# A change to a kernel

A Trainium2 kernel in raw Bass. Each change is traced through the code before it is run; then its result is given, and at the end why.

## The inputs

From the reference program:

~~~python
D_MODEL = 1024
BATCH = 1
SEQ = 512
DEPTH = 1
PLE_DIM = 256
SB_HEADS = 8
SB_HEAD_DIM = 64
SB_BLOCK = 128
RET_HEADS = 8
RET_QK_DIM = 64
RET_V_DIM = 128
RET_CHUNK = 128
ROPE_BASE = 10000.0
D_FF = 2816
CONV_WIDTH = 3
EPS = 1e-6
SB_W = SB_HEADS * SB_HEAD_DIM
RET_QK_W = RET_HEADS * RET_QK_DIM
RET_V_W = RET_HEADS * RET_V_DIM
IN_SPLITS = (SB_W, SB_W, SB_W, RET_QK_W, RET_QK_W, RET_V_W, RET_V_W, D_MODEL, D_MODEL)
D_IN = SB_W * 3 + RET_QK_W * 2 + RET_V_W * 2 + D_MODEL * 2
kernel_name = "hybrid_stickbreak_retention_convglu_ple"
_drawn_inputs = setup_inputs
def setup_inputs(seed: int = 0) -> dict:
    key = jax.random.key(seed)
    ks = jax.random.split(key, 20)
    def nrm(k, shape, fan_in):
        return jax.random.normal(k, shape, jnp.float32) * (fan_in ** -0.5)
    def gain(k, shape):
        return 1.0 + 0.1 * jax.random.normal(k, shape, jnp.float32)
    L = DEPTH
    return {
        "x": jax.random.normal(ks[0], (BATCH, SEQ, D_MODEL), jnp.float32),
        "p": jax.random.normal(ks[1], (DEPTH, BATCH, SEQ, PLE_DIM), jnp.float32),
        "g_mix": gain(ks[2], (L, D_MODEL)),
        "w_in": nrm(ks[3], (L, D_MODEL, D_IN), D_MODEL),
        "sb_q_gain": gain(ks[4], (L, SB_HEADS, SB_HEAD_DIM)),
        "sb_k_gain": gain(ks[5], (L, SB_HEADS, SB_HEAD_DIM)),
        "ret_norm_gain": gain(ks[6], (L, RET_HEADS, RET_V_DIM)),
        "w_branch_sb": nrm(ks[7], (L, SB_W, D_MODEL), SB_W),
        "w_branch_ret": nrm(ks[8], (L, RET_V_W, D_MODEL), RET_V_W),
        "w_out": nrm(ks[9], (L, D_MODEL, D_MODEL), D_MODEL),
        "g_ffn": gain(ks[10], (L, D_MODEL)),
        "w_up": nrm(ks[11], (L, D_MODEL, 2 * D_FF), D_MODEL),
        "conv_w": nrm(ks[12], (L, CONV_WIDTH, D_FF), CONV_WIDTH),
        "conv_b": 0.02 * jax.random.normal(ks[13], (L, D_FF), jnp.float32),
        "w_down": nrm(ks[14], (L, D_FF, D_MODEL), D_FF),
        "g_ple": gain(ks[15], (L, D_MODEL)),
        "w_ple_gate": nrm(ks[16], (L, D_MODEL, D_MODEL), D_MODEL),
        "w_ple_proj": nrm(ks[17], (L, PLE_DIM, D_MODEL), PLE_DIM),
    }
def setup_inputs(seed=0):
    import zlib
    import numpy as np
    out = dict(_drawn_inputs(seed))
    spreads = {}
    factors = {'sb_q_gain': 3.773, 'sb_k_gain': 3.613, 'conv_b': 6.035, 'g_ple': 3.797}
    for name, (base, spread) in spreads.items():
        noise = np.random.default_rng([zlib.crc32(name.encode()), seed]).standard_normal(out[name].shape)
        drawn = base * np.exp(spread * noise) if base else spread * noise
        out[name] = __import__('jax').numpy.asarray(drawn.astype(out[name].dtype))
    for name, factor in factors.items():
        out[name] = (out[name] * factor).astype(out[name].dtype)
    return out
~~~

## The kernel

This version passes the check below. Parts that the changes do not touch are left out, as marked.

~~~python
from contextlib import ExitStack
import concourse.bass as bass
from concourse import mybir
F32 = mybir.dt.float32
F32R = mybir.dt.float32r
I32 = mybir.dt.int32
ALU = mybir.AluOpType
ACT = mybir.ActivationFunctionType
P = 128
SEQ = 512
D = 1024
KD = D // P
NT = SEQ // P
PAIRS = 4
# ... lines 15 to 23 left out
GATE0 = PAIRS * SLOTS
# ... lines 25 to 30 left out
PLET0 = DOWN0 + KD
T_H, T_YR, T_YS = 0, 8, 16
T_SBQ, T_SBK, T_SBV = 20, 21, 22
T_RQ, T_RK, T_RV = 23, 24, 25
T_AT = 27
T_YQ = 27
T_SQ = 31
T_FSQ = 30
T_SBE, T_RE = 14, 15
T_X0 = 8
T_M = 20
T_G = 8
T_P = 30
N_TILES = 32
A_X = 0
A_RAW, A_SQ, A_SQY, A_SWAP, A_Y = 0, 2, 3, 4, 5
A_FAC, A_COS, A_G, A_T = 9, 10, 12, 14
A_AT, A_CP = 14, 16
A_YE, A_YX = 16, 14
A_SG = (10, 14, 8)
A_RS, A_ACC, A_CONV, A_C, A_SQR, A_U = 8, 9, 10, 12, 13, 16
A_P = 14
A_S = (12, 5, 13, 6)
A_SNAP = 7
# ... lines 55 to 61 stand in the diff
G_MIX, G_FFN, G_PLE, G_RET, G_SBQ, G_SBK = 0, 8, 16, 24, 32, 36
N_GAIN = 40
def build(nc, xT, pT, w_in, w_a, w_b, w_out, w_up, w_down, w_pg, w_pp, g_mix, g_ffn, g_ple, g_ret, g_sbq, g_sbk,
          conv_w, conv_b, consts, decay, rope, outT):
    with ExitStack() as ctx:
        def sb(name, shape, dt):
            return ctx.enter_context(nc.sbuf_tensor(name, shape, dt))
        def sem(name):
            return ctx.enter_context(nc.semaphore(name))
        hi = sb("hi", [P, N_TILES, SEQ], F32R)
        lo = sb("lo", [P, N_TILES, SEQ], F32R)
        fs = sb("fs", [P, N_F32, SEQ], F32)
        fs_flat = fs[:, :, :].rearrange("p t n -> p (t n)")
        w_f = [sb(f"w_f{r}", [P, 8, P], F32) for r in range(RING)]
        hi_ring = sb("w_hi", [P, RING, 8, P], F32R)
        lo_ring = sb("w_lo", [P, RING, 8, P], F32R)
        w_hi = [hi_ring[:, r, :, :] for r in range(RING)]
        w_lo = [lo_ring[:, r, :, :] for r in range(RING)]
        cst = sb("cst", [P, N_CONST, P], F32)
        ones_r = sb("ones_r", [P, P], F32R)
        mrev = sb("mrev", [P, SEQ], F32)
        block_r = sb("block_r", [P, P], F32R)
        rfac = sb("rfac", [P, 1], F32)
        gain = sb("gain", [P, N_GAIN, 1], F32)
        cw = sb("cw", [P, 4, FB, 1], F32)
        eps = sb("eps", [P, 1], F32)
        eps_sq = sb("eps_sq", [P, 1], F32)
        bank = [ctx.enter_context(nc.psum_tensor(f"dense{b}", [P, SEQ], F32)) for b in range(3)]
        z = ctx.enter_context(nc.psum_tensor("z", [P, 2, SEQ], F32))
        aty = ctx.enter_context(nc.psum_tensor("aty", [P, 3, SEQ], F32))
        misc, ybank = aty[:, 0, :], aty[:, 2, :]
        s_wdma = [sem(f"s_wdma{r}") for r in range(RING)]
        s_whi, s_wlo, s_used = sem("s_whi"), sem("s_wlo"), sem("s_used")
        s_cst, s_gmix, s_gain, s_eps, s_cr = sem("s_cst"), sem("s_gmix"), sem("s_gain"), sem("s_eps"), sem("s_cr")
        s_x = [sem(f"s_x{i}") for i in range(4)]
        s_warm = sem("s_warm")
        s_xsq, s_xst, s_rope, s_dec = sem("s_xsq"), sem("s_xst"), sem("s_rope"), sem("s_dec")
        s_xhi, s_xlo, s_xacc = sem("s_xhi"), sem("s_xlo"), sem("s_xacc")
        s_half, s_halfm = sem("s_half"), sem("s_halfm")
        s_hd = sem("s_hd")
        s_xln, s_xrs, s_hf, s_hhi, s_h = sem("s_xln"), sem("s_xrs"), sem("s_hf"), sem("s_hhi"), sem("s_h")
        s_evac = sem("s_evac")
        s_raw_done = sem("s_raw_done")
        s_sq, s_stat, s_rs, s_nrm, s_nhi = sem("s_sq"), sem("s_stat"), sem("s_rs"), sem("s_nrm"), sem("s_nhi")
        s_sqhi, s_sqlo = sem("s_sqhi"), sem("s_sqlo")
        s_vt, s_vhi = sem("s_vt"), sem("s_vhi")
        s_swap, s_rmul, s_rot, s_rhi = sem("s_swap"), sem("s_rmul"), sem("s_rot"), sem("s_rhi")
        s_recip, s_fac = sem("s_recip"), sem("s_fac")
        s_misc = sem("s_misc")
        s_z, s_beta, s_f, s_scan, s_a = sem("s_z"), sem("s_beta"), sem("s_f"), sem("s_scan"), sem("s_a")
        s_tr, s_athi, s_atlo = sem("s_tr"), sem("s_athi"), sem("s_atlo")
        s_ysum, s_yshi, s_yslo = sem("s_ysum"), sem("s_yshi"), sem("s_yslo")
        s_ysraw, s_ysmove, s_ysadd = sem("s_ysraw"), sem("s_ysmove"), sem("s_ysadd")
        s_zr, s_zd, s_rahi, s_ralo, s_vr, s_yr = (sem("s_zr"), sem("s_zd"), sem("s_rahi"), sem("s_ralo"), sem("s_vr"),
                                                  sem("s_yr"))
        s_yraw, s_ysq, s_ystat, s_yrs = sem("s_yraw"), sem("s_ysq"), sem("s_ystat"), sem("s_yrs")
        s_yqhi, s_yqlo = sem("s_yqhi"), sem("s_yqlo")
        s_silu, s_yn, s_yf, s_yrhi, s_yrlo = sem("s_silu"), sem("s_yn"), sem("s_yf"), sem("s_yrhi"), sem("s_yrlo")
        s_gate, s_sig, s_madd, s_mhi, s_mlo = sem("s_gate"), sem("s_sig"), sem("s_madd"), sem("s_mhi"), sem("s_mlo")
        s_read = sem("s_read")
        s_hsum, s_tsum, s_thi, s_tlo = sem("s_hsum"), sem("s_tsum"), sem("s_thi"), sem("s_tlo")
        s_ssum, s_shi, s_form = sem("s_ssum"), sem("s_shi"), sem("s_form")
        s_prod, s_snap, s_comb = sem("s_prod"), sem("s_snap"), sem("s_comb")
        s_xt, s_rsq, s_rehi, s_relo, s_acc = sem("s_xt"), sem("s_rsq"), sem("s_rehi"), sem("s_relo"), sem("s_acc")
        s_rst, s_rln, s_rrs = sem("s_rst"), sem("s_rln"), sem("s_rrs")
        s_achi, s_aclo = sem("s_achi"), sem("s_aclo")
        s_w1hi, s_w1lo = sem("s_w1hi"), sem("s_w1lo")
        s_qdup, s_rdup, s_zero = sem("s_qdup"), sem("s_rdup"), sem("s_zero")
        s_fsq, s_fsqlo, s_xvar, s_fvar = sem("s_fsq"), sem("s_fsqlo"), sem("s_xvar"), sem("s_fvar")
        s_halo, s_c0, s_c1, s_c2, s_gelu = sem("s_halo"), sem("s_c0"), sem("s_c1"), sem("s_c2"), sem("s_gelu")
        s_g, s_ghi, s_glo = sem("s_g"), sem("s_ghi"), sem("s_glo")
        s_cw, s_p, s_phi, s_plo = sem("s_cw"), sem("s_p"), sem("s_phi"), sem("s_plo")
        s_pg, s_y, s_out = sem("s_pg"), sem("s_y"), sem("s_out")
        def x_squares(p):
            return (A_T, A_T + 2, A_G, A_T + 2)[p]
        def first_square(t):
            return fs[:, (A_RS, A_FAC)[t], :]
        def t_acc(n):
            return (T_SQ, T_G)[n - 1]
        def ple_place(m):
            return 2 * m - (1 if m == KD - 1 else 0), 2 * m + 1 + (1 if m == KD - 2 else 0)
        def ple_gate_row(m):
            return fs[:, A_U + (1 if m == KD - 1 else 0), :]
        def width(i):
            return SEQ - P * i
        def read(tile):
            return tile - (OUT0 - 17)
        def a_sq(j, t):
# ... lines 150 to 155 stand in the diff
            return P * (i + 1)
        def group(g):
            return ((3,), (2, 0), (1,))[g]
        def group_width(g):
            return (SEQ, SEQ, 2 * P)[g]
        def turned_from(g):
            return ((1, 2, 0, 3), (1, 2, 3, 0), (1, 0))[g]
        def turned_to(g):
            return ((slice(2, 5, 2), slice(8, 10)), (slice(1, 8, 2),), (slice(0, 7, 6),))[g]
        def atlo_of(j, kb):
            return 3 * j + (3, 3, 2, 1)[kb]
        def flat(t):
            return t[:, T_AT:T_AT + 5, :].rearrange("p t n -> p (t n)")
        def at_blocks(t):
            return flat(t).rearrange("p (h b c) -> p h b c", h=2, b=10)
        def at_row(t, hd, kb):
            first = 10 * hd + (5, 0, 3, 9)[kb]
            return flat(t)[:, first * P:first * P + width(kb)]
        def r_group(g):
            return ((0,), (1,), (2, 3))[g]
        def r_width(g):
            return (SEQ, 3 * P, 3 * P)[g]
        def r_pair(t, g):
            at = T_AT + 2 * (g % 2)
# ... lines 180 to 189 left out
        def other(hd):
# ... lines 191 to 195 left out
        def v_bank(j):
            return ybank if isinstance(j, int) else misc
# ... lines 198 to 225 left out
        block = ctx.enter_context(nc.Block())
        @block.sync
        def _(sp):
            def load(c, r, src, kt, first=False):
                if not first:
                    sp.wait_ge(s_wlo, c - 2)
                sp.dma_start(w_f[r][:, 0:kt, :], src).then_inc(s_wdma[r], 16)
            def load_x(i):
                sp.dma_start(fs[:, A_X + 2 * i:A_X + 2 * i + 2, :], xT[:, 2 * i:2 * i + 2, :]).then_inc(s_x[i], 16)
            load(0, 0, w_in[0], 8, first=True)
            for i in range(4):
                load_x(i)
            load(1, 1, w_in[1], 8, first=True)
            sp.dma_start(cst[:, :, :], consts).then_inc(s_cst, 16)
            load(2, 2, w_in[2], 8, first=True)
            sp.dma_start(fs[:, A_COS:A_COS + 2, :], rope[:, :, :]).then_inc(s_rope, 16)
            def load_fac(j):
                for hd in range(2):
                    sp.dma_start(fs[64 * hd:64 * hd + 64, A_FAC, :],
                                 decay[j][0, hd, :].partition_broadcast(64)).then_inc(s_dec, 16)
            for c in range(3, 8):
                load(c, c % RING, w_in[c], 8)
                if c == 6:
                    sp.wait_ge(s_stat, 2)
# ... lines 250 to 260 stand in the diff
                    sp.dma_start(by_head(hd)[other(hd), tile, :].bitcast(F32), by_head(hd)[own(hd), tile, :].bitcast(F32)).then_inc(done, 16)
            def double_rq(j):
                sp.wait_ge(s_rhi, 2 * j + 1)
                double(T_RQ, s_rdup)
            def double_sbq(j):
                sp.wait_ge(s_nhi, 2 * j + 1)
                double(T_SBQ, s_qdup)
# ... lines 268 to 279 stand in the diff
                    if s == 11:
                        double_sbq(j + 1)
                    pair_loads(j, s)
# ... lines 283 to 288 stand in the diff
            load(GATE0 + 3, 0, w_in[GATE0 + 3], 8)
            load(GATE0 + 4, 1, w_a[0], 4)
            load(GATE0 + 5, 2, w_b[0], 8)
            with sp.Fori(0, 2) as it:
                for mm in range(3):
                    c = MERGE0 + 12 * it + 4 * mm
                    m = 3 * it + (mm + 1)
                    load(c, (4 * mm) % RING, w_in[GATE0 + 2 + 2 * m], 8)
                    load(c + 1, (4 * mm + 1) % RING, w_in[GATE0 + 3 + 2 * m], 8)
                    load(c + 2, (4 * mm + 2) % RING, w_a[m], 4)
                    load(c + 3, (4 * mm + 3) % RING, w_b[m], 8)
            load(OUT0 - 2, 0, w_a[7], 4)
            load(OUT0 - 1, 1, w_b[7], 8)
            load(OUT0, OUT0 % RING, w_out[0], 8)
            with sp.Fori(0, 2) as it:
                for mm in range(3):
                    m = 3 * it + (mm + 1)
                    load(OUT0 + m, (OUT0 + 1 + mm) % RING, w_out[m], 8)
            load(OUT0 + 7, (OUT0 + 7) % RING, w_out[7], 8)
            load(UP0, UP0 % RING, w_up[0], 8)
            load(UP0 + 1, (UP0 + 1) % RING, w_up[1], 8)
            with sp.Fori(0, 7) as it:
                for q in range(6):
                    u = 6 * it + (2 + q)
                    load(UP0 + u, (UP0 + 2 + q) % RING, w_up[u], 8)
            with sp.Fori(0, KD) as m:
# ... lines 315 to 323 left out
            def store(m):
                sp.wait_ge(s_y, m + 1)
                sp.dma_start(outT[m], fs[:, A_X + m, :]).then_inc(s_out, 16)
            for m in range(KD - 2):
                load_pg(m)
                load_pp(m)
                if m >= 4:
                    store(m - 4)
            load_pg(6)
            load_pg(7)
            store(2)
            load_pp(6)
            load_pp(7)
            for m in range(3, KD - 2):
                store(m)
            sp.wait_ge(s_y, KD)
            sp.dma_start(outT[KD - 2], fs[:, A_X + KD - 2, :]).then_inc(s_out, 16)
            for half in range(2):
                cols = slice(half * SEQ // 2, (half + 1) * SEQ // 2)
                sp.wait_ge(s_y, KD + 1 + half)
                sp.dma_start(outT[KD - 1][:, cols], fs[:, A_X + KD - 1, cols]).then_inc(s_out, 16)
            sp.wait_ge(s_out, 16 * (KD + 1))
        @block.gpsimd
        def _(pool):
            for col, src, n in ((G_SBQ, g_sbq, 4), (G_SBK, g_sbk, 4), (G_RET, g_ret, 8), (G_FFN, g_ffn, 8),
                                (G_PLE, g_ple, 8)):
                pool.dma_start(gain[:, col:col + n, 0], src).then_inc(s_gain, 16)
            pool.dma_start(cw[:, 0:3, :, 0], conv_w).then_inc(s_cw, 16)
# ... lines 352 to 358 stand in the diff
        def _(pe):
            mm = nc.tensor.matmul
            def split3(out, w1, w0, x1, x0, start, stop, skip=False):
                mm(out, w1, x1, start=start, stop=False, skip_group_check=skip)
                mm(out, w1, x0, start=False, stop=False, skip_group_check=skip)
                return mm(out, w0, x1, start=False, stop=stop, skip_group_check=skip)
            def chunk(c, r, b, kt, tile0, hooks=None, k_first=0, last=True, before=None, halved=False, used=1):
                if halved:
                    pe.wait_ge(s_w1lo, 1)
                else:
                    pe.wait_ge(s_wlo, c + 1)
                out = bank[b][:, :]
                for k in range(kt):
                    if before and k in before:
                        pe.wait_ge(*before[k])
                    ins = split3(out, w_hi[r][:, k, :], w_lo[r][:, k, :], hi[:, tile0 + k, :],
                                 lo[:, tile0 + k, :], start=(k_first + k == 0), stop=(last and k == kt - 1))
                    if k == kt - 1:
                        ins.then_inc(s_used, used)
                    if hooks and k in hooks:
                        hooks[k]()
            def stat(w, src, done):
                return mm(misc, cst[:, w, :], fs[:, src, :], start=True, stop=True).then_inc(done, 1)
            def stat_qk(j, t, free):
# ... lines 383 to 422 left out
            def sb_scores(j, g):
                if g == 0:
                    pe.wait_ge(s_raw_done, RAWS * j + 2)
                    if not isinstance(j, int):
# ... lines 427 to 431 left out
                for i in group(g):
                    if isinstance(j, int):
                        ins = heads_scores(i, T_SBQ, T_SBK, slice(0, keys(i)), at)
                    else:
                        ins = stacked_scores(i, slice(0, keys(i)), at, T_SBK, T_SBE, T_SBQ)
                    at += keys(i)
                ins.then_inc(s_z, 1)
            def sb_turn(j, g):
                if g == 0:
                    if not isinstance(j, int):
# ... lines 442 to 445 left out
                pe.wait_ge(s_a, 3 * j + g + 1)
                for hd in range(2):
                    for to, kb in enumerate(turned_from(g)):
                        ins = nc.tensor.transpose(aty[:, hd, to * P:(to + 1) * P],
                                                  fs[:, A_AT + hd, kb * P:(kb + 1) * P], cst[:, C_IDENT, :])
                ins.then_inc(s_tr, 1)
            def sb_values(j, hd, kb):
                if hd == 0 and kb == NT - 1:
                    pe.wait_ge(s_raw_done, RAWS * j + 3)
                    if not isinstance(j, int):
# ... lines 456 to 532 left out
            def back(j, prev):
# ... lines 534 to 558 left out
                before = {k: (s_h, 1 + max(H_ORDER.index(x) for x in range(k + 1))) for k in range(KD)}
# ... lines 560 to 570 left out
            with pe.Fori(1, PAIRS) as j:
                front(j, j - 1, SLOTS * j)
                back(j, j - 1)
            last = PAIRS - 1
            front(PAIRS, last, GATE0, tail=True)
# ... lines 576 to 593 left out
            pe.wait_ge(s_yslo, PAIRS)
            branch_a(GATE0 + 4, 1, 1)
            pe.wait_ge(s_gate, 3)
            branch_b(GATE0 + 5, 2, 2, before={6: (s_yrlo, PAIRS)})
# ... lines 598 to 643 left out
            with pe.Fori(0, 2) as it:
# ... lines 645 to 655 left out
            with pe.Fori(0, 7) as it:
# ... lines 657 to 665 left out
            with pe.Fori(0, 2) as it:
# ... lines 667 to 690 left out
        def _(act):
# ... lines 692 to 703 left out
            def raw_square(p):
# ... lines 705 to 707 left out
                run(fs[:, rows:rows + 2, :], fs[:, A_X + 2 * p:A_X + 2 * p + 2, :], ACT.Square, s_xsq)
# ... lines 709 to 713 left out
            for k in range(KD):
# ... lines 715 to 718 left out
                run(hi[:, T_X0 + k, :], fs[:, A_X + k, :], ACT.Identity, s_xhi, scale=gain[:, G_MIX + k, :])
# ... lines 720 to 728 left out
            def evac(j, s):
                act.wait_ge(s_used, SLOTS * j + s + 1)
                if s in RAW_OF:
                    n = RAW_OF[s]
                    act.wait_ge(s_raw_done, RAWS * j + n - (1 if n > 1 else 2))
                    dst = fs[:, A_RAW + n % 2, :]
# ... lines 735 to 765 left out
            def high_qk(j, t):
                act.wait_ge(s_nrm, 2 * j + t + 1)
                raw = a_raw(j, t)
                if isinstance(j, int):
                    ins = nc.scalar.copy(hi[:, T_SBQ + t, :], fs[:, raw, :])
                else:
                    for hd in range(2):
                        ins = nc.scalar.copy(by_head(hd)[own(hd), T_SBQ + t, :], fs[own(hd), raw, :])
                ins.then_inc(s_nhi, 1)
            def high_rot(j, t):
                act.wait_ge(s_fac, 2 * j + t + 1)
                raw = A_RAW + (3 + t) % 2
                for hd in range(2):
                    ins = nc.scalar.copy(by_head(hd)[own(hd), T_RQ + t, :], fs[own(hd), raw, :])
                ins.then_inc(s_rhi, 1)
            def zero_half(tile):
                act.wait_ge(s_used, RAW_X)
                for hd in range(2):
                    run(by_head(hd)[other(hd), tile, :], fs[other(hd), A_COS, :], ACT.Identity, s_zero, scale=0.0)
# ... lines 785 to 793 left out
                act.wait_ge(s_yf, j + 1)
                nc.scalar.copy(hi[:, bass.ds(T_YR + 2 * j, 2), :], fs[:, A_Y:A_Y + 2, :]).then_inc(s_yrhi, 1)
            def r_high(j, g):
                act.wait_ge(s_zd, 3 * j + g + 1)
                if g < 2:
                    act.wait_ge(s_ysum, 2 * j + 2)
                else:
                    act.wait_ge(s_vr, 3 * j + 1)
                nc.scalar.copy(r_pair(hi, g), z[:, :, 0:r_width(g)]).then_inc(s_rahi, 1)
            def y_raw(j):
                act.wait_ge(s_vr, 3 * j + 3)
                nc.scalar.copy(fs[:, A_Y:A_Y + 2, :], aty[:, 1:3, :]).then_inc(s_yraw, 1)
            def y_square(j):
                act.wait_ge(s_yraw, j + 1)
                run(norm_y_pair(), fs[:, A_Y:A_Y + 2, :], ACT.Square, s_ysq)
            def y_square_high(j):
                act.wait_ge(s_ysq, j + 1)
                nc.scalar.copy(yq(hi), norm_y_pair()).then_inc(s_yqhi, 1)
            def sigmoid_tables():
                nc.scalar.preload_act_table_set("sigmoid_and_others")
            def silu(j):
                act.wait_ge(s_evac, EVACS * j + 7)
                g = fs[:, A_G:A_G + 2, :]
                run(g, g, ACT.Silu, s_silu)
# ... lines 818 to 823 stand in the diff
                to, src = slice(64 * hd, 64 * hd + 64), slice(64 - 64 * hd, 128 - 64 * hd)
                act.dma_start(fs[to, A_YX, :], fs[src, A_YE + hd, :]).then_inc(s_ysmove, 16)
            def y_high(j):
                act.wait_ge(s_ysadd, 2 * j + 2)
                nc.scalar.copy(hi[:, T_YS + j, :], fs[:, A_YE, :]).then_inc(s_yshi, 1)
            def sb_factors(j, g):
                act.wait_ge(s_z, 3 * j + g + 1)
                if g == 0 and not isinstance(j, int):
                    act.wait_ge(s_ysadd, 2 * j)
                if g or not isinstance(j, int):
                    act.wait_ge(s_tr, 3 * j + g)
                zz = z[:, :, 0:group_width(g)]
                run(fs[:, A_AT:A_AT + 2, 0:group_width(g)], zz, ACT.Sigmoid, s_beta)
                act.wait_ge(s_beta, 3 * j + g + 1)
                run(zz, zz, ACT.Sigmoid, s_f, scale=-1.0)
            def sb_high(j, g):
                act.wait_ge(s_tr, 3 * j + g + 1)
                first = 0
                for to in turned_to(g):
                    n = len(range(10)[to]) * P
                    ins = nc.scalar.copy(at_blocks(hi)[:, :, to, :],
                                         aty[:, 0:2, first:first + n].rearrange("p h (b c) -> p h b c", c=P))
                    first += n
                ins.then_inc(s_athi, 1)
            def ahead(j, s):
                q = s + 2
                high(3 * j + q // 3, q % 3)
            def start():
                ahead(0, 1)
                first_square_of(1)
                act.wait_ge(s_xst, 1)
                run(fs[:, A_G + 1, :], misc, ACT.Identity, s_xvar, scale=EPS * 64 / D)
                act.wait_ge(s_fsqlo, 1)
                run(fs[:, A_RS, :], misc, ACT.Ln, s_xln, scale=1.0 / D, bias=eps[:, :])
                ahead(0, 2)
                first_log(0)
                first_exp(0)
                first_log(1)
                first_exp(1)
                high_qk(0, 0)
                high_qk(0, 1)
                act.wait_ge(s_xln, 1)
                run(fs[:, A_RS, :], fs[:, A_RS, :], ACT.Exp, s_xrs, scale=-0.5)
# ... lines 867 to 873 stand in the diff
                high_rv(prev, 0)
                ahead(prev, 8)
                high_rv(prev, 1)
                y_move(prev, 1)
                r_high(prev, 0)
                ahead(j, 0)
                r_high(prev, 1)
                evac(j, 0)
                square_high(j, 0)
                ahead(j, 1)
                r_high(prev, 2)
                norm_qk(j, 0, 3 * j)
                evac(j, 1)
                square_high(j, 1)
                high_qk(j, 0)
                ahead(j, 2)
                y_raw(prev)
                norm_qk(j, 1, 3 * j + 1)
                high_qk(j, 1)
                evac(j, 2)
                y_square(prev)
            def first_back():
                sb_factors(0, 0)
                high_v(0)
                ahead(0, 3)
                high_h(0)
                high_h(1)
                ahead(0, 4)
                sb_high(0, 0)
                sb_factors(0, 1)
                high_h(2)
                high_h(4)
                ahead(0, 5)
                sb_high(0, 1)
                sb_factors(0, 2)
                high_h(3)
# ... lines 910 to 926 stand in the diff
                high_v(j)
                y_high(prev)
                norm_y(prev, 3 * j + 2)
                sigmoid_tables()
                sb_factors(j, 0)
                evac(j, 3)
                ahead(j, 4)
                evac(j, 4)
                sb_high(j, 0)
                sb_factors(j, 1)
                ahead(j, 5)
                evac(j, 5)
                ahead(j, 6)
                sb_high(j, 1)
                sb_factors(j, 2)
                sb_high(j, 2)
                evac(j, 6)
                high_y(prev)
                high_rot(j, 0)
                y_out(j, 0)
                ahead(j, 7)
                high_rot(j, 1)
                silu(j)
                y_move(j, 0)
# ... lines 951 to 953 left out
            with act.Fori(1, PAIRS) as j:
                front(j, j - 1)
                back(j, j - 1)
            last = PAIRS - 1
# ... lines 958 to 965 left out
            ahead(PAIRS, 0)
            r_high(last, 1)
            raw_gate(0)
            ahead(PAIRS, 1)
# ... lines 970 to 975 left out
            act.wait_ge(s_ysadd, 2 * PAIRS)
# ... lines 977 to 979 left out
            norm_y(last, 3 * PAIRS)
# ... lines 981 to 985 left out
            act.wait_ge(s_ystat, PAIRS)
# ... lines 987 to 1056 left out
            act.dma_start(fs[:, A_X:A_X + 8, :], xT).then_inc(s_xt, 16)
# ... lines 1058 to 1062 left out
            def residual(t, n, col):
                act.wait_ge(s_read, read(t))
                x = fs[:, A_X + n, :]
# ... lines 1066 to 1071 left out
            def norm_res(n):
                act.wait_ge(s_rst, n)
                run(fs[:, A_RS, :], misc, ACT.Ln, s_rln, scale=1.0 / D, bias=eps[:, :])
                act.wait_ge(s_rln, n)
                run(fs[:, A_RS, :], fs[:, A_RS, :], ACT.Exp, s_rrs, scale=-0.5)
            high((OUT0 + 3) // 3, (OUT0 + 3) % 3)
            residual(OUT0, 0, G_FFN)
            with act.Fori(0, 2) as it:
# ... lines 1080 to 1102 left out
            with act.Fori(0, 7) as it:
# ... lines 1104 to 1123 left out
            with act.Fori(0, 2) as it:
# ... lines 1125 to 1147 left out
        def _(dve):
            def tt(out, a, b, op, done):
                return nc.vector.tensor_tensor(out, a, b, op).then_inc(done, 1)
# ... lines 1151 to 1160 left out
            def raw_split(k):
                dve.wait_ge(s_xhi, k + 1)
                stt(lo[:, T_X0 + k, :], fs[:, A_X + k, :], gain[:, G_MIX + k, :], hi[:, T_X0 + k, :], ALU.mult,
# ... lines 1164 to 1181 left out
            tt(w_lo[1][:, 4:8, :], w_f[1][:, 4:8, :], w_hi[1][:, 4:8, :], ALU.subtract, s_wlo)
            dve.wait_ge(s_cst, 16)
            nc.vector.tensor_copy(block_r[:, :], cst[:, C_BLOCK, :]).then_inc(s_cr, 1)
            nc.vector.tensor_copy(ones_r[:, :], cst[:, C_ONES, :]).then_inc(s_cr, 1)
            dve.wait_ge(s_cr, 1)
            tt(mrev[:, 1:P + 1], cst[:, C_IDENT, ::-1], cst[:, C_IDENT, ::-1], ALU.mult, s_cr)
            stt(cst[:, C_NEGU, :], cst[:, C_NEGU, :], 1.0, cst[:, C_IDENT, :], ALU.add, ALU.add, s_cr)
            raw_sum(0)
            raw_sum(1)
            low(0, 2)
            raw_sum(2)
            raw_sum(3)
            def first_square_low(t):
                dve.wait_ge(s_fsq, 2 * t + 2)
                if t == 0:
                    dve.wait_ge(s_cr, 5)
                tt(lo[:, T_FSQ + t, :], first_square(t), hi[:, T_FSQ + t, :], ALU.subtract, s_fsqlo)
            first_square_low(0)
            low(1, 0)
            first_square_low(1)
            def scaled_gain():
                dve.wait_ge(s_gain, 16 * 5)
                g8 = gain[:, G_SBQ:G_SBQ + PAIRS, 0]
                nc.vector.tensor_scalar(g8, g8, 0.125, None, ALU.mult).then_inc(s_cr, 1)
# ... lines 1206 to 1211 stand in the diff
                    ALU.subtract, s_h)
            def evac_x(s):
                dve.wait_ge(s_used, s + 1)
                if s in RAW_OF:
                    if s == 2:
                        dve.wait_ge(s_raw_done, 1)
                    else:
                        dve.wait_ge(s_h, 2)
                    dst = v_raw(0, s)
                else:
                    dve.wait_ge(s_raw_done, 3)
                    dst = A_G + s - 5
                nc.vector.tensor_tensor(fs[:, dst, :], bank[s % 3][:, :], fs[:, A_RS, :],
                                        ALU.mult).then_inc(s_evac, 3 if s == 2 else 1)
            def square(j, t):
                dve.wait_ge(s_evac, EVACS * j + t + 1)
                r = fs[:, a_raw(j, t), :]
                if t == 1:
                    dve.wait_ge(s_nrm, 2 * j + 1)
                tt(fs[:, a_sq(j, t), :], r, r, ALU.mult, s_sq)
            def square_low(j, t):
                dve.wait_ge(s_sq, 2 * j + t - 1)
                dve.wait_ge(s_sqhi, 2 * j + t - 1)
                tt(lo[:, T_SQ, :], fs[:, A_SQ, :], hi[:, T_SQ, :], ALU.subtract, s_sqlo)
            def first_variance(t):
                dve.wait_ge(s_xvar, 1)
                dve.wait_ge(s_stat, t + 1)
                tt(fs[:, a_sq(0, t), :], fs[:, A_G + 1, :], z[:, t, :], ALU.add, s_fvar)
            def first_norm(t):
                dve.wait_ge(s_rs, t + 1)
                stt(fs[:, a_raw(0, t), :], bank[t][:, :], gain[:, (G_SBQ, G_SBK)[t], :], fs[:, a_sq(0, t), :],
                    ALU.mult, ALU.mult, s_nrm)
            def norm(j, t):
                dve.wait_ge(s_rs, 2 * j + t + 1)
                r = fs[:, a_raw(j, t), :]
                col = (G_SBQ, G_SBK)[t]
                stt(r, r, gain[:, col + j, :], fs[:, a_sq(j, t), :], ALU.mult, ALU.mult, s_nrm)
            def stacked_low(raw, tile, part):
                for hd in range(2):
                    t, x = by_head(hd), fs[own(hd), raw, :]
                    out = t[other(hd), tile, :] if part is None else t[own(hd), part, :]
                    ins = nc.vector.tensor_tensor(out, x, t[own(hd), tile, :], ALU.subtract)
                ins.then_inc(s_raw_done, 1)
            def low_qk(j, t):
                dve.wait_ge(s_nhi, 2 * j + t + 1)
                raw = a_raw(j, t)
                if isinstance(j, int):
                    tt(lo[:, T_SBQ + t, :], fs[:, raw, :], hi[:, T_SBQ + t, :], ALU.subtract, s_raw_done)
                else:
# ... lines 1261 to 1271 stand in the diff
                raw = fs[:, A_RAW + (3 + t) % 2, :]
                if t == 0:
                    dve.wait_ge(s_dec, 32 * (j + 1))
                    nc.vector.reciprocal(rfac[:, :], fs[:, A_FAC, SEQ - 1:SEQ]).then_inc(s_recip, 1)
                    dve.wait_ge(s_rot, 2 * j + 1)
                    tt(raw, raw, fs[:, A_FAC, :], ALU.mult, s_fac)
                else:
                    dve.wait_ge(s_recip, j + 1)
                    dve.wait_ge(s_rot, 2 * j + 2)
                    stt(raw, raw, rfac[:, :], fs[:, A_FAC, ::-1], ALU.mult, ALU.mult, s_fac)
            def low_rot(j, t):
                dve.wait_ge(s_rhi, 2 * j + t + 1)
                if t == 0 and isinstance(j, int):
                    dve.wait_ge(s_used, RAW_X)
                stacked_low(A_RAW + (3 + t) % 2, T_RQ + t, T_RE if t == 0 else None)
            def low_v(j):
                dve.wait_ge(s_vhi, 3 * j + 1)
                for hd in range(2):
                    ins = nc.vector.tensor_tensor(sb_v(hd)[:, :, 1, :], v_turned(j, hd), sb_v(hd)[:, :, 0, :],
                                                  ALU.subtract)
                ins.then_inc(s_raw_done, 1)
            def low_rv(j, half):
                dve.wait_ge(s_vhi, 3 * j + 2 + half)
                tt(rv_rows(lo, half), rv_bank(half), rv_rows(hi, half), ALU.subtract, s_raw_done)
            def r_masked(j, g):
# ... lines 1297 to 1299 left out
                tt(d, d, mask, ALU.mult, s_zd)
# ... lines 1301 to 1306 left out
            def y_norm(j):
                dve.wait_ge(s_yrs, j + 1)
                for hd in range(2):
                    y = fs[:, A_Y + hd, :]
                    col = G_RET + hd + 2 * j
                    stt(y, y, gain[:, col, :], norm_y_pair()[:, hd, :], ALU.mult, ALU.mult, s_yn)
            def y_swish(j):
# ... lines 1314 to 1316 left out
                tt(y, y, fs[:, A_G:A_G + 2, :], ALU.mult, s_yf)
            def low_y(j):
                dve.wait_ge(s_yrhi, j + 1)
                pair = bass.ds(T_YR + 2 * j, 2)
                tt(lo[:, pair, :], fs[:, A_Y:A_Y + 2, :], hi[:, pair, :], ALU.subtract, s_yrlo)
            def sb_weights(j, g):
                dve.wait_ge(s_f, 3 * j + g + 1)
                if g or not isinstance(j, int):
                    dve.wait_ge(s_a, 3 * j + g)
                if g == 0 and not isinstance(j, int):
                    dve.wait_ge(s_yslo, j)
                def scan(hd, to, width, last):
                    skip = 1 if to == 0 else 0
                    nc.vector.tensor_tensor_scan(fs[:, A_CP + hd, to + skip:to + width],
                                                 z[:, hd, last - skip:last - width:-1],
                                                 mrev[:, skip:width], 0.0, ALU.mult, ALU.max).then_inc(s_scan, 1)
# ... lines 1333 to 1339 left out
                a = fs[:, A_AT:A_AT + 2, 0:group_width(g)]
                tt(a, a, fs[:, A_CP:A_CP + 2, group_width(g) - 1::-1], ALU.mult, s_a)
# ... lines 1342 to 1349 left out
                    first += n
                ins.then_inc(s_atlo, 1)
            def y_add(j):
                dve.wait_ge(s_ysmove, 32 * (j + 1))
                for hd in range(2):
                    rows = slice(64 * hd, 64 * hd + 64)
                    tt(fs[rows, A_YE, :], fs[rows, A_YE + hd, :], fs[rows, A_YX, :], ALU.add, s_ysadd)
            def y_low(j):
                dve.wait_ge(s_yshi, j + 1)
                tt(lo[:, T_YS + j, :], fs[:, A_YE, :], hi[:, T_YS + j, :], ALU.subtract, s_yslo)
            def ahead(j, s):
                q = s + 2
                low(3 * j + q // 3, q % 3)
            def start():
                first_variance(0)
                first_variance(1)
                zero_column()
                scaled_gain()
                ahead(0, 2)
                dve.wait_ge(s_cr, 7)
                first_norm(0)
                first_norm(1)
                low_qk(0, 0)
                low_qk(0, 1)
# ... lines 1374 to 1381 stand in the diff
                ahead(0, 3)
                low_v(0)
                sb_low(0, 0)
                sb_weights(0, 1)
                low_h(0)
                ahead(0, 4)
                low_h(1)
                evac_x(3)
                sb_low(0, 1)
                sb_weights(0, 2)
                ahead(0, 5)
                evac_x(4)
                sb_low(0, 2)
# ... lines 1395 to 1400 stand in the diff
                low_h(5)
                rotate(0, 0)
# ... lines 1403 to 1412 stand in the diff
            def front(j, prev):
                low_rv(prev, 0)
                r_masked(prev, 0)
                ahead(prev, 8)
                r_low(prev, 0)
                low_rv(prev, 1)
                ahead(j, 0)
                r_masked(prev, 1)
                r_low(prev, 1)
                square(j, 0)
                square_low(j, 0)
                ahead(j, 1)
                r_masked(prev, 2)
                r_low(prev, 2)
                norm(j, 0)
                y_add(prev)
                square(j, 1)
                square_low(j, 1)
                low_qk(j, 0)
                ahead(j, 2)
                norm(j, 1)
                low_qk(j, 1)
                y_square_low(prev)
            def back(j, prev):
# ... lines 1437 to 1462 left out
            with dve.Fori(1, PAIRS) as j:
                front(j, j - 1)
                back(j, j - 1)
            last = PAIRS - 1
# ... lines 1467 to 1471 left out
            ahead(PAIRS, 0)
            r_masked(last, 1)
            r_low(last, 1)
            ahead(PAIRS, 1)
# ... lines 1476 to 1490 left out
            dve.wait_ge(s_fac, 2 * PAIRS)
# ... lines 1492 to 1529 left out
            dve.wait_ge(s_yf, PAIRS)
            form_sum(2, h11, form_raw(1), 3, 2)
            def branch(m, t, used, b, ring):
                g = fs[:, A_SG[ring] + t, :]
                dve.wait_ge(s_used, used)
                tt(g, bank[b][:, :], g, ALU.mult, s_read)
# ... lines 1536 to 1610 left out
            def residual(n, phase, col, used, b):
                x = fs[:, A_X + n, :]
# ... lines 1613 to 1616 left out
                stt(lo[:, T_H + n, :], x, gain[:, col + n, :], hi[:, T_H + n, :], ALU.mult, ALU.subtract,
# ... lines 1618 to 1620 left out
                if isinstance(n, int) and n == 0:
# ... lines 1622 to 1631 left out
            with dve.Fori(0, 2) as it:
# ... lines 1633 to 1638 left out
            cv, rs = fs[:, A_C, :], fs[:, A_RS, :]
            def gate_path(f, b):
                dve.wait_ge(s_used, UP0 + 2 * f + 1)
                tt(a_pad[:, 2:], bank[b][:, :], rs, ALU.mult, s_read)
                dve.wait_ge(s_c0, f + 1)
                stt(cv, a_pad[:, 1:SEQ + 1], cw[:, 1, f, :], cv, ALU.mult, ALU.add, s_c1)
                dve.wait_ge(s_c1, f + 1)
                stt(cv, a_pad[:, 0:SEQ], cw[:, 0, f, :], cv, ALU.mult, ALU.add, s_c2)
            def value_path(f, b):
                u = fs[:, A_U, :]
                dve.wait_ge(s_used, UP0 + 2 * f + 2)
                tt(u, bank[b][:, :], rs, ALU.mult, s_read)
                dve.wait_ge(s_gelu, f + 1)
                dve.wait_ge(s_read, read(UP0 + 1 + 2 * f))
                tt(u, u, cv, ALU.mult, s_g)
# ... lines 1654 to 1663 left out
            with dve.Fori(0, 7) as it:
# ... lines 1665 to 1684 left out
            with dve.Fori(0, 2) as it:
# ... lines 1686 to 1693 left out
            def ple_gate(m):
# ... lines 1695 to 1698 left out
                tt(ple_gate_row(m), bank[(PLET0 + at) % 3][:, :], rs, ALU.mult, s_read)
            def ple_out(m):
                at = ple_place(m)[1]
                x, t = fs[:, A_X + m, :], ple_gate_row(m)
                dve.wait_ge(s_pg, m + 1)
                dve.wait_ge(s_used, PLE0 + at + 1)
                tt(t, bank[(PLET0 + at) % 3][:, :], t, ALU.mult, s_read)
                dve.wait_ge(s_read, read(PLET0 + at))
                tt(x, x, t, ALU.add, s_y)
            def ple_out_half(m, half):
                n = 2 * (m - (KD - 2)) + half + 1
                cols = slice(half * SEQ // 2, (half + 1) * SEQ // 2)
                x, t = fs[:, A_X + m, cols], ple_gate_row(m)[:, cols]
                dve.wait_ge(s_pg, m + 1)
                dve.wait_ge(s_half, n)
                tt(t, half_bank(m, half), t, ALU.mult, s_halfm)
# ... lines 1715 to 1735 left out
def _constants(np):
# ... lines 1737 to 1744 left out
    heads = np.arange(2 * PAIRS)
# ... lines 1746 to 1748 left out
    decay = decay.reshape(PAIRS, 2, P, SEQ).transpose(0, 2, 1, 3).astype(np.float32)
# ... lines 1750 to 1755 left out
def kernel(**inputs):
# ... lines 1757 to 1762 left out
    for j in range(PAIRS):
# ... lines 1764 to 1771 left out
    laid = {
# ... lines 1773 to 1778 left out
        "g_ret": cols(a["ret_norm_gain"], 8), "g_sbq": cols(a["sb_q_gain"], PAIRS),
        "g_sbk": cols(a["sb_k_gain"], PAIRS),
# ... lines 1781 to 1793 left out
~~~

## The check

Each version is built for the chip and then run in the instruction-level simulator with its race detector on. The run must end, and the outputs must be finite and agree with the reference within bounds. A version can fail by a data race, a semaphore race, a deadlock, NaN or inf, wrong values, a read of memory that it has not written, or a refusal by the build. The simulator fills memory that was never written with NaN and refuses most reads of bytes that still belong to an earlier tile.

## Change 1, to the kernel above

~~~diff
--- before.py
+++ after.py
@@ -55,7 +55,7 @@
 HALF = SEQ // 2
 T_FORM = {1: 30, 2: 28, 4: 26}
 N_F32 = 18
-H_DVE = 4
+H_DVE, H_POOL = 4, 2
 H_ORDER = (0, 1, 2, 4, 3, 5, 6, 7)
 C_ONES, C_BLOCK, C_IDENT, C_NEGU, C_NEG1, C_MASK = range(6)
 N_CONST = 6
@@ -150,6 +150,8 @@
             return A_T + t if isinstance(j, int) else A_SQ
         def v_raw(j, s):
             return A_G if isinstance(j, int) and s == 2 and j == 0 else A_RAW + RAW_OF[s] % 2
+        def a_swap(j, t):
+            return (A_CP + 1, A_AT + 1)[t] if isinstance(j, int) and j == 0 else A_SWAP
         def a_raw(j, t):
             return A_G + t if isinstance(j, int) else A_RAW + t
         def keys(i):
@@ -250,11 +252,13 @@
                     load_fac(0)
             def swap_halves(j, t):
                 sp.wait_ge(s_evac, EVACS * j + 4 + t)
-                if t == 1:
+                if isinstance(j, int) and j == 0:
+                    sp.wait_ge(*((s_a, 3), (s_tr, 3))[t])
+                elif t == 1:
                     sp.wait_ge(s_rot, 2 * j + 1)
                 raw = A_RAW + (3 + t) % 2
                 for b in range(4):
-                    sp.dma_start(fs[32 * b:32 * b + 32, A_SWAP, :],
+                    sp.dma_start(fs[32 * b:32 * b + 32, a_swap(j, t), :],
                                  fs[32 * (b ^ 1):32 * (b ^ 1) + 32, raw, :]).then_inc(s_swap, 16)
             def double(tile, done):
                 for hd in range(2):
@@ -268,12 +272,11 @@
             def pair_loads(j, s):
                 c = SLOTS * j + s + 5
                 if s == 4:
-                    sp.wait_ge(s_h, 4)
                     swap_halves(j, 0)
                 if s == 5:
                     swap_halves(j, 1)
                 load(c, (s + 5) % RING, w_in[c], 8)
-            with sp.Fori(0, PAIRS - 1) as j:
+            def pair(j):
                 for s in range(3, 3 + SLOTS):
                     if s == 7:
                         double_rq(j)
@@ -283,6 +286,9 @@
                     if s == 10:
                         sp.wait_ge(s_fac, 2 * j + 2)
                         load_fac(j + 1)
+            pair(0)
+            with sp.Fori(1, PAIRS - 1) as j:
+                pair(j)
             for s in range(3, 7):
                 pair_loads(PAIRS - 1, s)
             double_rq(PAIRS - 1)
@@ -352,7 +358,7 @@
             pool.dma_start(cw[:, 3, :, 0], conv_b).then_inc(s_cw, 16)
             pool.wait_ge(s_xrs, 1)
             pool.wait_ge(s_hd, H_DVE)
-            for n in H_ORDER[H_DVE:]:
+            for n in H_ORDER[H_DVE:H_DVE + H_POOL]:
                 x = fs[:, A_X + n, :]
                 nc.gpsimd.tensor_tensor(x, x, fs[:, A_RS, :], ALU.mult).then_inc(s_hf, 1)
         @block.tensor
@@ -818,6 +824,8 @@
                 ln_exp_tables()
             def y_out(j, hd):
                 act.wait_ge(s_ysum, 2 * j + hd + 1)
+                if hd and isinstance(j, int):
+                    act.wait_ge(s_rot, 1)
                 nc.scalar.copy(fs[:, A_YE + hd, :], ybank).then_inc(s_ysraw, 1)
             def y_move(j, hd):
                 act.wait_ge(s_ysraw, 2 * j + hd + 1)
@@ -867,7 +875,12 @@
                 sigmoid_tables()
             def high_h(k):
                 n = H_ORDER.index(k)
-                act.wait_ge(*((s_hd, n + 1) if n < H_DVE else (s_hf, n + 1 - H_DVE)))
+                if n < H_DVE:
+                    act.wait_ge(s_hd, n + 1)
+                elif n < H_DVE + H_POOL:
+                    act.wait_ge(s_hf, n + 1 - H_DVE)
+                else:
+                    act.wait_ge(s_hd, n + 1 - H_POOL)
                 nc.scalar.activation(hi[:, T_H + k, :], fs[:, A_X + k, :], ACT.Identity,
                                      scale=gain[:, G_MIX + k, :]).then_inc(s_hhi, 1)
             def front(j, prev):
@@ -910,17 +923,17 @@
                 high_h(5)
                 ahead(0, 6)
                 sb_high(0, 2)
-                high_h(6)
                 zero_half(T_RE)
                 y_out(0, 0)
+                high_h(6)
                 high_h(7)
                 silu(0)
                 y_move(0, 0)
                 y_out(0, 1)
                 high_rot(0, 0)
-                zero_half(T_SBE)
                 ahead(0, 7)
                 high_rot(0, 1)
+                zero_half(T_SBE)
             def back(j, prev):
                 y_square_high(prev)
                 ahead(j, 3)
@@ -1206,6 +1219,9 @@
             def zero_column():
                 dve.wait_ge(s_xacc, 4)
                 nc.vector.memset(fs[:, A_CP:A_CP + 2, 0:1], 0.0).then_inc(s_cr, 1)
+            def scaled_h(n):
+                x = fs[:, A_X + n, :]
+                tt(x, x, fs[:, A_RS, :], ALU.mult, s_hd)
             def low_h(k):
                 dve.wait_ge(s_hhi, H_ORDER.index(k) + 1)
                 stt(lo[:, T_H + k, :], fs[:, A_X + k, :], gain[:, G_MIX + k, :], hi[:, T_H + k, :], ALU.mult,
@@ -1261,11 +1277,11 @@
                     stacked_low(raw, T_SBQ + t, T_SBE if t == 0 else None)
             def rotate(j, t):
                 dve.wait_ge(s_swap, 64 * (2 * j + t + 1))
-                raw, other = fs[:, A_RAW + (3 + t) % 2, :], fs[:, A_SWAP, :]
+                raw, other = fs[:, A_RAW + (3 + t) % 2, :], fs[:, a_swap(j, t), :]
                 tt(raw, raw, fs[:, A_COS, :], ALU.mult, s_rmul)
                 tt(other, other, fs[:, A_COS + 1, :], ALU.mult, s_rmul)
             def rotate_sum(j, t):
-                raw, other = fs[:, A_RAW + (3 + t) % 2, :], fs[:, A_SWAP, :]
+                raw, other = fs[:, A_RAW + (3 + t) % 2, :], fs[:, a_swap(j, t), :]
                 dve.wait_ge(s_rmul, 4 * j + 2 * t + 2)
                 tt(raw, raw, other, ALU.add, s_rot)
             def decayed(j, t):
@@ -1374,8 +1390,7 @@
                 dve.wait_ge(s_xrs, 1)
                 evac_x(2)
                 for n in H_ORDER[:H_DVE]:
-                    x = fs[:, A_X + n, :]
-                    tt(x, x, fs[:, A_RS, :], ALU.mult, s_hd)
+                    scaled_h(n)
                 dve.wait_ge(s_rope, 16)
             def first_back():
                 sb_weights(0, 0)
@@ -1395,6 +1410,8 @@
                 ahead(0, 6)
                 evac_x(5)
                 low_h(2)
+                scaled_h(6)
+                scaled_h(7)
                 low_h(4)
                 evac_x(6)
                 low_h(3)
@@ -1403,10 +1420,10 @@
                 rotate_sum(0, 0)
                 decayed(0, 0)
                 low_h(6)
-                low_h(7)
                 rotate(0, 1)
                 rotate_sum(0, 1)
                 decayed(0, 1)
+                low_h(7)
                 low_rot(0, 0)
                 ahead(0, 7)
                 low_rot(0, 1)
~~~

### Trace

1. The diff, hunk by hunk.
- Constants: `H_POOL = 2` is added; `H_DVE` stays 4.
- `a_swap(j, t)`: pair 0 gets fs row 17 (`A_CP + 1`) for t=0 and row 15 (`A_AT + 1`) for t=1. All other pairs get row 4.
- `swap_halves`: for j=0 it waits `s_a` 3 (t=0) or `s_tr` 3 (t=1). For j=0 the wait on `s_rot` is gone.
- `pair_loads`: `s_wait_ge(s_h, 4)`, that is `sp.wait_ge(s_h, 4)`, is removed. Pair 0 is peeled and `Fori(1, PAIRS - 1)` remains.
- gpsimd scales only `H_ORDER[4:6]`.
- `y_out`: hd=1 with an integer j also waits `s_rot` 1.
- `high_h`: three-way choice between `s_hd` and `s_hf`.
- ACT `first_back`: `high_h(6)` comes after `y_out(0, 0)`; `zero_half(T_SBE)` comes last.
- DVE: `scaled_h` is added, `rotate` and `rotate_sum` use `a_swap`, `scaled_h(6)` and `scaled_h(7)` are added, and `low_h(7)` moves after `decayed(0, 1)`.

2. Scaling split. `H_ORDER` is (0,1,2,4,3,5,6,7). DVE scales 0,1,2,4, giving `s_hd` 4. Pool scales 3,5, giving `s_hf` 2. DVE then scales 6 and 7, giving `s_hd` 5 and 6. `high_h(3)` has n=4 and waits `s_hf` 1; `high_h(5)` waits `s_hf` 2; `high_h(6)` waits `s_hd` 6+1-2=5; `high_h(7)` waits 6. Each row is scaled exactly once, before its reader. Pool's `s_hd` 4 is reached in `start`. The counts close.

3. Does `low_h` still find `s_hhi` in order? ACT issues 0,1,2,4,3,5,6,7, so `low_h(6)` waits 7 and `low_h(7)` waits 8. DVE issues 0,1,5-before-6, and 7 last; each waits on its own index. Closed.

4. Row 17 for t=0: is anything live in it? Its pair 0 readers are the scan products `tt(a, a, fs[:, A_CP:A_CP + 2, ...], ALU.mult, s_a)`, one `s_a` per group. `s_a` 3 means the third product is finished, and the third group's scans precede it. The next foreign writer is `y_out(0, 1)`, `A_YE + 1` = 17, on ACT. Its new `act.wait_ge(s_rot, 1)` follows `tt(raw, raw, other, ALU.add, s_rot)`, the last read of row 17. Closed.

5. Row 15 for t=1: the transposes read `fs[:, A_AT + hd, ...]`, and `ins.then_inc(s_tr, 1)` rides the last transpose of each group, so `s_tr` 3 frees rows 14 and 15. `y_move(0, 0)` writes row 14 only. The next writer of row 15 is `sb_factors(1, 0)` on ACT. It stands after `high_rot(0, 1)`, which waits `s_fac` 2, and that increment comes from a DVE instruction behind `dve.wait_ge(s_rot, 2 * j + 2)`. Closed.

6. Removed `s_h` 4: it protected x row 4 while `A_SWAP` was the destination for pair 0. Pair 0 no longer writes row 4. Pair 1's swap waits on `s_evac` of pair 1, long behind `low_h(4)`. The source rows 1 and 0 are covered by `s_evac` 4 and 5: `evac_x(2)` adds 3, `evac_x(3)` makes 4 and `evac_x(4)` makes 5.

7. Could the new waits form a cycle? SP at s=4 waits `s_a` 3, from `sb_weights(0, 2)`. Before it DVE needs `ahead(0, 3)` and `ahead(0, 4)`, chunks 5 and 6, already issued in the `range(3, 8)` loop. SP at s=5 waits `s_tr` 3, which is PE work behind `s_a` 3. ACT's `y_out(0, 1)` waits `s_rot` 1; DVE gets there through `low_h(5)`, `rotate(0, 0)` and `rotate_sum(0, 0)`, and ACT issued `high_h(5)` and `silu(0)` earlier. `low_h(6)` needs `high_h(6)`, which is before `y_out(0, 1)`. `low_h(7)` needs `high_h(7)`, also before it. `low_rot(0, 0)` needs `high_rot(0, 0)`, after `y_out(0, 1)`, whose `s_rot` 1 is already given. PE's own order is partly left out, so an unseen link cannot be excluded, but no printed line closes a cycle.

8. `zero_half(T_SBE)` later: `zero_half(T_RE)` is still first, so the first `s_zero` increments still mean T_RE. T_SBE is used by the stacked path, which only runs for a non-integer j, with ACT's later program order behind it. The waits on `s_zero` are left out.

9. The semaphore `s_swap`. Each `swap_halves` call issues four DMAs, each `.then_inc(s_swap, 16)`, so t=0 contributes 64 and t=1 another 64. The consumers wait `dve.wait_ge(s_swap, 64 * (2 * j + t + 1))`: 64 for t=0 and 128 for t=1. Is the wait for 64 met only by the t=0 DMAs? Before the change t=1 waited `s_rot` 1, which follows `rotate(0, 0)` passing its wait for 64. That made all four earlier DMAs complete before any later one was issued.

10. Following the new path for pair 0 on SP: at s=4, wait `s_evac` 4 and `s_a` 3, issue four DMAs into row 17, then `load(9)` waits `s_wlo` 7. At s=5, wait `s_evac` 5 and `s_tr` 3, issue four DMAs into row 15. `s_wlo` 7 comes from chunk 6 in `ahead(0, 4)`. `s_evac` 5 comes from `evac_x(4)`. `s_tr` 3 comes from `sb_turn(0, 2)`, which waits `s_a` 3. On DVE both `ahead(0, 4)` and `evac_x(4)` precede `rotate(0, 0)`. None of them depends on `s_swap` or on the row 17 DMAs having landed.

11. So up to eight DMAs can be in flight on `s_swap` when `rotate(0, 0)` waits for 64. Do the shared SP queue and issue order settle it? The Trainium skill's DMA page ("Why a DMA increments its semaphore by 16 and not by 1") says that engines finish independently, and that when two DMAs in flight share one semaphore, the later one's increments can fill the earlier one's count. Its section on HWDGE ordering says completion is not FIFO per issuing engine. Each swap DMA has 32 partitions, so 16 engines post increments separately. Increments from row 15's copies can raise `s_swap` to 64 while part of row 17 is still in flight. `tt(other, other, fs[:, A_COS + 1, :], ...)` would then read and overwrite row 17 beside that DMA.

12. For later pairs the `elif t == 1` wait on `s_rot` still holds, and pair 1's t=0 swap waits pair 1's evacuation, past pair 0's rotation. The fault is limited to pair 0. Other multi-DMA counts in view, such as `s_dec` at `32 * (j + 1)`, `s_ysmove` at `32 * (j + 1)` and `s_gain` at `16 * 5`, wait for the full total issued so far; this one no longer does.

13. Weighing: row reuse, scaling counts and waits all close. The one open item is `s_swap` 64, which the t=0 and t=1 increments can both meet once `s_rot` no longer separates them. It depends on no data value, only on a missing order, and it is met in pair 0. The data race on row 17 is its consequence, so the forecast is a semaphore race at `rotate(0, 0)`. The remaining chance of passing lies in the detector treating DMAs of one queue as ordered.

Verdict before the run: it fails with a semaphore race (chance of passing: 14 in 100).

### Result

The version failed with a semaphore race.

~~~text
SemaphoreRace: DVE (I-5009) waits for semaphore $142 s_swap >= 64, which can be met by SP (I-78) (incremented it to 16), SP (I-79) (incremented it to 32), SP (I-80) (incremented it to 48), SP (I-81) (incremented it to 64) and also by SP (I-81) (incremented it to 64), SP (I-86) (incremented it to 80), SP (I-87) (incremented it to 96), SP (I-88) (incremented it to 112): on hardware the wait may pass after either.
~~~

## Trying a fix

Steps 9 to 11 found this: DVE I-5009 waits `s_swap` >= 64, which SP I-78 to I-81 (row 17) or early increments among I-86, I-87 and I-88 (row 15) can meet. Each `t` needs its own semaphore; restoring the `s_rot` wait would undo the early swap.

~~~diff
--- before.py
+++ after.py
@@ -106,5 +106,6 @@
         s_sqhi, s_sqlo = sem("s_sqhi"), sem("s_sqlo")
         s_vt, s_vhi = sem("s_vt"), sem("s_vhi")
-        s_swap, s_rmul, s_rot, s_rhi = sem("s_swap"), sem("s_rmul"), sem("s_rot"), sem("s_rhi")
+        s_swap = [sem(f"s_swap{t}") for t in range(2)]
+        s_rmul, s_rot, s_rhi = sem("s_rmul"), sem("s_rot"), sem("s_rhi")
         s_recip, s_fac = sem("s_recip"), sem("s_fac")
         s_misc = sem("s_misc")
@@ -260,5 +261,5 @@
                 for b in range(4):
                     sp.dma_start(fs[32 * b:32 * b + 32, a_swap(j, t), :],
-                                 fs[32 * (b ^ 1):32 * (b ^ 1) + 32, raw, :]).then_inc(s_swap, 16)
+                                 fs[32 * (b ^ 1):32 * (b ^ 1) + 32, raw, :]).then_inc(s_swap[t], 16)
             def double(tile, done):
                 for hd in range(2):
@@ -1277,5 +1278,5 @@
                     stacked_low(raw, T_SBQ + t, T_SBE if t == 0 else None)
             def rotate(j, t):
-                dve.wait_ge(s_swap, 64 * (2 * j + t + 1))
+                dve.wait_ge(s_swap[t], 64 * (j + 1))
                 raw, other = fs[:, A_RAW + (3 + t) % 2, :], fs[:, a_swap(j, t), :]
                 tt(raw, raw, fs[:, A_COS, :], ALU.mult, s_rmul)
~~~

Each rotation now waits for 64 more on its own semaphore, which only its four copies supply. The next pair's copies for the same `t` follow an evacuation that likely comes after the earlier rotation. One more semaphore is taken; the printed list suggests room for it. A left-out use of `s_swap`, or a fault of the peeled pair's new order that the first message hid, is the remaining risk. Both seem small beside the closed count. Chance of passing: 85 in 100.

The patched version passed the check.

The run bears out that a semaphore per `t` clears the message, and it met no fault that the first had hidden; it was not run on a chip. The patch cures the fault, keeps the early swap and costs one semaphore. The cause's "early increments among I-86, I-87 and I-88" falls short: they total 48, and the message's second set includes I-81. The order that the forecast calls "likely" also shows in printed lines: ACT issues the next pair's `evac` calls after `high_rot(j, 1)`, which waits for `s_fac` from DVE instructions behind both rotations. That reading takes `EVACS`, whose value is left out, to be the number of `s_evac` increments of one pair. The forecast's view of left-out uses of `s_swap` was a guess.

## Why change 1 failed

In the passing kernel, `sp.wait_ge(s_rot, 2 * j + 1)` held the t=1 copies until `rotate(0, 0)` had passed its wait. The Trainium skill's DMA page gives the deciding rule: DMAs in flight on one semaphore can fill each other's count. By that page a chip could be harmed too: DVE could read and overwrite row 17 before a copy lands there. Not run on a chip.

The trace in hindsight. Steps 10 and 11 decided it and hold. The counts of steps 2 and 6 also hold when recounted: `s_hd` 5 and 6, and `s_evac` 3, then 4 and 5.

The simulator pass of the patched version, which keeps the rows and new waits, settles for the checker the doubts in steps 4 to 8: row reuse, cycles and the moved `zero_half(T_SBE)`. Step 7 left PE's order open. Step 8 rested on left-out `s_zero` waits. Step 5's account of the next writer of row 15 also rested partly on left-out lines, such as `norm_y_pair`. The row 17 data race named in step 13 as a consequence goes with the patch.

To carry over. When a change gives two DMA groups separate buffers and drops the wait between them, check whether they still count on one semaphore. The dropped wait may also have kept the second group's increments out of the first group's threshold.
